# A change to a kernel

A Trainium2 kernel in raw Bass. Each change is traced through the code before it is run; then its result is given, and at the end why.

## The inputs

From the reference program:

~~~python
D_MODEL = 1024
BATCH = 1
SEQ = 256
DEPTH = 2
MEM_LEN = 256
HEAD_DIM = 128
A_HEADS = 8
B_HEADS = 8
A_WIDTH = A_HEADS * HEAD_DIM
B_WIDTH = B_HEADS * HEAD_DIM
EVEN_WIDTH = A_WIDTH + B_WIDTH
EVEN_IN = 3 * A_WIDTH + 3 * B_WIDTH + EVEN_WIDTH
C_WIDTH = D_MODEL
C_BLOCKS = 8
C_BLOCK_DIM = C_WIDTH // C_BLOCKS
CONV_WIDTH = 4
RG_C = 8.0
D_HEADS = 8
D_WIDTH = D_HEADS * HEAD_DIM
ODD_WIDTH = C_WIDTH + D_WIDTH
ODD_IN = C_WIDTH + 3 * D_WIDTH + ODD_WIDTH
HGRN_CHUNK = 32
RET_CHUNK = 64
MOBA_BLOCK = 256
MOBA_TOPK = 3
MOBA_QCHUNK = 16
ROPE_THETA = 500000.0
ROPE_DIM = HEAD_DIM // 4
RET_THETA = 10000.0
XA_HEADS = 4
XA_HEAD_DIM = 128
XA_WIDTH = XA_HEADS * XA_HEAD_DIM
N_EVEN = (DEPTH + 1) // 2
N_ODD = DEPTH // 2
EPS = 1e-6
kernel_name = 'hybrid_hgrn2_moba_rglru_retention'
~~~

The reference program's inputs, by name, type and shape:

~~~text
x: float32 [1, 256, 1024]
mem: float32 [1, 256, 1024]
positions: int32 [1, 256]
hgrn_lb_logits: float32 [3, 1024]
ev_norm: float32 [1, 1024]
ev_w_in: float32 [1, 1024, 8192]
ev_hgrn_gain: float32 [1, 1024]
ev_w_out: float32 [1, 2048, 1024]
od_norm: float32 [1, 1024]
od_w_in: float32 [1, 1024, 6144]
od_conv_w: float32 [1, 4, 1024]
od_conv_b: float32 [1, 1024]
od_rg_wa: float32 [1, 8, 128, 128]
od_rg_ba: float32 [1, 1024]
od_rg_wx: float32 [1, 8, 128, 128]
od_rg_bx: float32 [1, 1024]
od_rg_lambda: float32 [1, 1024]
od_ret_gain: float32 [1, 1024]
od_ret_bias: float32 [1, 1024]
od_w_out: float32 [1, 2048, 1024]
xa_norm: float32 [2, 1024]
xa_mem_norm: float32 [2, 1024]
xa_wq: float32 [2, 1024, 512]
xa_wkv: float32 [2, 1024, 1024]
xa_wo: float32 [2, 512, 1024]
final_norm: float32 [1024]
~~~

## The kernel

This version passes the check below. Parts that the changes do not touch are left out, as marked.

~~~python
from contextlib import ExitStack
import numpy as np
import concourse.bass as bass
from concourse import mybir
F32 = mybir.dt.float32
F32R = mybir.dt.float32r
I32 = mybir.dt.int32
ALU = mybir.AluOpType
ACT = mybir.ActivationFunctionType
AX_X = mybir.AxisListType.X
P = 128
S = 256
D = 1024
KC = D // P
T = S // P
# ... lines 16 to 60 left out
def hybrid_trunk(nc, I, out):
    with ExitStack() as ctx:
        def sb(name, shape, dt=F32):
            return ctx.enter_context(nc.sbuf_tensor(name, shape, dt))
        def sem(name):
            return ctx.enter_context(nc.semaphore(name))
        raw = sb("raw_weights", [P, 2, 4096])
        w_hi = sb("w_hi", [P, 4, 1024], F32R)
        w_lo = sb("w_lo", [P, 4, 1024], F32R)
        xT_hi = sb("xT_hi", [P, KC, S], F32R)
        xT_lo = sb("xT_lo", [P, KC, S], F32R)
        y_hi = sb("y_hi", [P, 2 * KC, S], F32R)
        y_lo = sb("y_lo", [P, 2 * KC, S], F32R)
        x_sb = sb("x_residual", [P, T, D])
        memT = sb("memT", [P, KC, S])
        W = sb("work", [P, 6, 1024])
        v_sb = sb("v_rows", [P, T, 512])
        zs = sb("z_silu", [P, 4, S])
        att = sb("att", [P, 4, 3 * P])
        junk = sb("junk", [P, 1024])
        shared = sb("shared_rows", [P, 2048])
        prm_rows = sb("prm_rows", [P, 2, P])
        prm = sb("prm", [P, N_ROWS])
        const = sb("const", [P, N_CONST])
        ident = sb("ident", [P, P])
        avg = sb("avg", [P, P])
        v_sum = sb("v_sum", [P, T, 4, 1])
# ... lines 88 to 97 left out
        lbp = sb("lbp", [P, 6, KC])
        soft = sb("soft", [P, 8, KC])
        st = sb("stats", [P, 64])
        def wview(i, n=1):
            return W[:, i:i + n, :].rearrange("p a b -> p (a b)")
        mem_rows = shared[:, :].rearrange("p (t d) -> p t d", t=T)
        rg_w = shared[:, :].rearrange("p (m h c) -> p m h c", m=4, h=4)
# ... lines 105 to 111 stand in the diff
        first_landed = [sem(f"first_landed{q}") for q in range(4)]
        w_landed = [sem(f"w_landed{i}") for i in range(2)]
        hi_ready = sem("hi_ready")
        lo_ready = sem("lo_ready")
        quarter_used = sem("quarter_used")
        bank_free = [sem(f"bank_free{i}") for i in range(4)]
        x_landed = [sem(f"x_landed{t}") for t in range(T)]
        a_squared = sem("a_squared")
        mem_landed = sem("mem_landed")
        gain_landed = sem("gain_landed")
# ... lines 122 to 126 left out
        masks_filled = sem("masks_filled")
        masks_ready = sem("masks_ready")
        prm_turned = sem("prm_turned")
        prm_ready = sem("prm_ready")
        lb_max = sem("lb_max")
        lb_exp = sem("lb_exp")
        soft_abs = sem("soft_abs")
        soft_exp = sem("soft_exp")
# ... lines 135 to 148 stand in the diff
        normed = sem("normed")
        turned = sem("turned")
        memT_ready = sem("memT_ready")
        xT_hi_ready = sem("xT_hi_ready")
        xT_lo_ready = sem("xT_lo_ready")
# ... lines 154 to 158 left out
        v_ready = sem("v_ready")
# ... lines 160 to 162 left out
        f_sig = sem("f_sig")
# ... lines 164 to 205 left out
        def blocks(i):
            return W[:, i, :].rearrange("p (h t) -> p h t", h=4)
        def pairs(i):
            return W[:, i, :].rearrange("p (h r c) -> p h r c", h=4, r=4)
        def param(name, k):
            c = PARAM_AT[name] + k
            return prm[:, c:c + 1]
# ... lines 213 to 233 left out
        def raw_quarter(n, q):
            kind = SLABS[n][2]
            r = raw[:, n % 2, :]
            if kind == "F":
                return r.rearrange("p (k c) -> p k c", k=KC)[:, :, P * q:P * q + P]
            if kind == "T":
                return r.rearrange("p (k c) -> p k c", k=KC)[:, 2 * q:2 * q + 2, :]
            return r.rearrange("p (k c) -> p k c", k=4)[:, 2 * (q % 2):2 * (q % 2) + 2,
                                                        512 * (q // 2):512 * (q // 2) + 512]
        def ring_quarter(ring, n, q):
            return ring[:, q, :].rearrange("p (k c) -> p k c", k=KC if SLABS[n][2] == "F" else 2)
        def bank(n, u, half=0):
            return proj[2 * ((TURN[n] + half) % 2) + u]
        def free_of(n, u, half=0):
            return bank_free[2 * ((TURN[n] + half) % 2) + u]
        def filled(eng, n, u, half=0):
            kind = SLABS[n][2]
            eng.wait_ge(quarter_used, 4 * n + (2 * u + 2 if kind == "F" else 2 * half + 2 if kind == "W" else 4))
# ... lines 252 to 261 left out
        def _(sp):
            for t in range(T):
                sp.dma_start(x_sb[:, t, :], I["x"][0][P * t:P * t + P, :]).then_inc(x_landed[t], 16)
            def first_quarter(q):
                sp.dma_start(raw_quarter(0, q), dram_slab(0)[:, :, P * q:P * q + P]).then_inc(first_landed[q], 16)
            for q in range(4):
                first_quarter(q)
            for n in range(1, NSLAB):
                if n == 2:
                    sp.dma_start(const[:], I["shape_constants"]).then_inc(pos_landed, 16)
                    sp.dma_start(memT[:, 0, :].bitcast(I32), I["positions"].broadcast_to([P, S])).then_inc(pos_landed, 16)
                if n >= 2:
                    sp.wait_ge(lo_ready, 4 * (n - 1))
                if n == slab("B", "z", 0):
                    sp.dma_start(mem_rows, I["mem"][0].rearrange("(t p) d -> p t d", p=P)).then_inc(mem_landed, 16)
# ... lines 277 to 283 left out
            sp.wait_ge(turned, 4 * 5)
            sp.dma_start(fgain, I["final_norm"].rearrange("(a d) -> a d", a=1).broadcast_to([P, D])
                         ).then_inc(fgain_landed, 16)
            sp.wait_ge(fin_ready, 1)
            sp.dma_start(out[0][0:P, :], x_sb[:, 0, :]).then_inc(out_landed, 16)
            sp.wait_ge(fin_ready, 2)
            sp.dma_start(out[0][P:S, 0:512], x_sb[:, 1, 0:512]).then_inc(out_landed, 16)
            sp.wait_ge(out_landed, 16 * 3)
        @block.gpsimd
        def _(pool):
            pool.memset(ident[:], 0.0)
            pool.drain()
            pool.affine_select(out=ident[:], in_=ident[:], compare_op=ALU.not_equal, fill=1.0, base=0,
# ... lines 297 to 306 stand in the diff
                       src.rearrange("a (k p) -> (a k) p", p=P) if len(src.shape) == 2 else
                       src.rearrange("a b (k p) -> (a b k) p", p=P))
# ... lines 309 to 321 stand in the diff
                      allow_small_or_imprecise_dtypes=True)
            pool.drain()
            for c in (0, 2 * P):
# ... lines 325 to 330 left out
            pool.drain().then_inc(masks_ready, 1)
            def y_low(i):
                G = i % 4
                pool.wait_ge(y_hi_ready, i + 1 + 2 * (i >= 4))
                pool.tensor_tensor(y_lo[:, 4 * G:4 * G + 4, :], y_src(i), y_hi[:, 4 * G:4 * G + 4, :].bitcast(F32),
                                   ALU.subtract).then_inc(y_lo_ready, 1)
            def keys_carried(g):
# ... lines 338 to 346 left out
                pool.tensor_tensor(pairs(1)[:, :, 0:4:2, :], pairs(0)[:, :, 0:4:2, :],
                                   f[:, :, 1:8:4, :].broadcast_to([P, 4, 2, 64]), ALU.mult)
# ... lines 349 to 351 left out
            def rg_products(g):
                pool.wait_ge(igate_ready, g + 1)
                xf = conv_out(g)
                pool.tensor_tensor(blocks(4), blocks(4), xf, ALU.mult)
                pool.wait_ge(decay_ready, g + 1)
                pool.drain()
                pool.tensor_tensor(xf, blocks(5), blocks(5), ALU.mult).then_inc(a_squared, 1)
# ... lines 359 to 369 left out
        def _(act):
            def ahead(n, q):
                n, q = divmod(4 * n + q + 3, 4)
                if n >= NSLAB:
                    return
                if n == 0:
                    act.wait_ge(first_landed[q], 16)
                elif q == 0:
                    act.wait_ge(w_landed[n % 2], 16 * ((n + 1) // 2))
                if n >= 1:
# ... lines 380 to 394 stand in the diff
                    if k % 2 == 0:
                        act.wait_ge(turned, j0 + k // 2 + 1)
                    act.activation(xT_hi[:, k, :], head[k // 2][:, S * (k % 2):S * (k % 2) + S], ACT.Copy,
                                   scale=param(gain, gk + k)).then_inc(xT_hi_ready, 1)
            def mn_high(layer):
                for k in range(KC):
                    act.activation(y_hi[:, k, :], memT[:, k, :], ACT.Copy,
                                   scale=param("xa_mem_norm", KC * layer + k)).then_inc(mn_hi_ready, 1)
            def silu(n):
                i = {"A": 0, "B": 2, "C": 4, "D": 6}[SLABS[n][0]] + SLABS[n][3]
                filled(act, n, 1)
                if i:
                    act.wait_ge(y_ready, i)
                for u in range(2):
                    act.activation(zs[:, 2 * u:2 * u + 2, :], bank(n, u)[:].rearrange("p (h t) -> p h t", h=2),
                                   ACT.Silu).then_inc(z_ready, 1)
                act.drain().then_inc(free_of(n, 0), 1)
                act.nop().then_inc(free_of(n, 1), 1)
            def copy_bank(n, u, dst, s):
                filled(act, n, u)
                act.activation(dst, bank(n, u)[:], ACT.Copy).then_inc(s, 1)
                act.drain().then_inc(free_of(n, u), 1)
# ... lines 417 to 460 stand in the diff
            act.activation(soft[:, 2, :], soft[:, 1, :], ACT.Exp, scale=-1.0).then_inc(soft_exp, 1)
            def squares_a(g):
                for u in range(2):
                    act.wait_ge(o_psum, 2 * g + u + 1)
                    act.activation(W[:, 5, 512 * u:512 * u + 512], head[u][:], ACT.Square).then_inc(o_square, 1)
            def rstd_a(g):
                for u in range(2):
                    act.wait_ge(ms_psum, 2 * g + u + 1)
                    act.activation(W[:, 5, 512 * u:512 * u + 512], head[2 + u][:], ACT.Ln, bias=st[:, 60:61])
# ... lines 470 to 483 stand in the diff
                    ahead(f, 0)
                    silu(slab("A", "z", 0))
                ahead(f, 1)
                ahead(f, 2)
                forget_gate(f, g, 0)
                ahead(f, 3)
                ahead(i, 0)
# ... lines 491 to 498 stand in the diff
                    rstd_a(0)
                ahead(i, 2)
                ahead(i, 3)
                act.wait_ge(b_ready, g + 1)
                act.activation(wview(0), wview(2), ACT.Exp, scale=-1.0).then_inc(exps_ready, 1)
# ... lines 504 to 513 stand in the diff
                ahead(q, 2)
                ahead(q, 3)
# ... lines 516 to 523 left out
            def softmax_exp(i, h, moba):
                act.wait_ge(row_max, i)
                for t in range(T):
# ... lines 527 to 531 left out
                    src = pr if moba else head[h][:, 256 * t:256 * t + 256]
                    act.activation(pr, src, ACT.Exp, bias=st[:, 24 + c:25 + c], scale=SCALE,
                                   accum_out=st[:, 32 + c:33 + c]).then_inc(probs, 1)
            def stage_b(g):
# ... lines 536 to 566 left out
                if g:
                    for j in range(4):
                        act.wait_ge(turned, 4 + j + 1)
                        act.activation(memT[:, 2 * j:2 * j + 2, :], head[j][:].rearrange("p (k t) -> p k t", k=2),
                                       ACT.Copy).then_inc(memT_ready, 1)
# ... lines 572 to 585 left out
            def cross_high(layer, u):
                act.wait_ge(o_psum, 8 + 2 * layer + (4 if layer else 0) + u + 1)
                act.activation(y_hi[:, KC + 2 * u:KC + 2 * u + 2, :], head[u][:].rearrange("p (h t) -> p h t", h=2),
                               ACT.Copy).then_inc(y_hi_ready, 1)
            def cross(layer):
# ... lines 591 to 611 left out
                def query(h):
                    act.wait_ge(quarter_used, 4 * nq + h + 1)
                    act.activation(blocks(0)[:, h, :], bank(nq, h % 2, h // 2)[:, 0:S], ACT.Copy).then_inc(q_rows, 1)
                    act.drain().then_inc(free_of(nq, h % 2, h // 2), 1)
# ... lines 616 to 726 left out
            def decays(g):
# ... lines 728 to 730 left out
                for h in range(4):
                    act.activation(blocks(5)[:, h, :], blocks(3)[:, h, :], ACT.Exp,
                                   scale=soft[:, 7, 4 * g + h:4 * g + h + 1])
            def tanhs(g):
                act.drain()
                for h in range(4):
                    last = act.activation(blocks(3)[:, h, :], blocks(3)[:, h, :], ACT.Tanh,
                                          scale=soft[:, 6, 4 * g + h:4 * g + h + 1])
                last.then_inc(decay_ready, 1)
            def root_c(g):
                act.wait_ge(one_minus, g + 1)
                act.activation(wview(3), wview(3), ACT.Sqrt).then_inc(root_ready, 1)
            def stage_c(g):
                cx, z = slab("C", "x", g), slab("C", "z", g)
                cxp = wview(0, 2)[:, 0:4 * (S + 3)].rearrange("p (h t) -> p h t", h=4)
                def rows(u):
# ... lines 747 to 749 left out
                    act.activation(cxp[:, 2 * u:2 * u + 2, 3:S + 3], bank(cx, u)[:].rearrange("p (h t) -> p h t", h=2),
                                   ACT.Copy).then_inc(cx_ready, 1)
                    act.drain().then_inc(free_of(cx, u), 1)
# ... lines 753 to 775 left out
            def rstd_d(g):
# ... lines 777 to 780 left out
                act.activation(wview(4), wview(4), ACT.Exp, scale=-0.5).then_inc(o_rstd, 1)
            def dm(g, h):
# ... lines 783 to 785 left out
                act.activation(dmask[:, h, :], dist[:], ACT.Exp, scale=const[:, C_LOG_G + i:C_LOG_G + i + 1],
                               bias=st[:, 61:62]).then_inc(dmask_ready, 1)
# ... lines 788 to 793 left out
            def stage_d(g):
# ... lines 795 to 843 left out
                for u in range(2):
                    act.wait_ge(o_psum, 10 + 2 * g + u + 1)
                    act.activation(W[:, 5, 512 * u:512 * u + 512], head[u][:], ACT.Square).then_inc(o_square, 1)
# ... lines 847 to 857 left out
            for t in range(T):
                act.wait_ge(x_added, 15 + t)
                act.drain()
                act.activation(junk[:, 0:512], x_sb[:, t, 512:1024], ACT.Square, accum_out=st[:, 2 + t:3 + t])
                act.drain()
                act.activation(st[:, 6 + t:7 + t], st[:, 2 + t:3 + t], ACT.Sqrt, scale=1.0 / D,
                               bias=st[:, 4 + t:5 + t]).then_inc(last_root, 1)
            act.wait_ge(last_rstd, 1)
            act.activation(x_sb[:, 1, 512:1024], W[:, 3, 512:1024], ACT.Copy, scale=st[:, 9:10]).then_inc(fin_act, 1)
            act.wait_ge(fin_act, 1)
            act.dma_start(out[0][P:S, 512:1024], x_sb[:, 1, 512:1024]).then_inc(out_landed, 16)
        @block.vector
        def _(dve):
            def ahead(n, q):
                n, q = divmod(4 * n + q + 3, 4)
                if n >= NSLAB:
                    return
                dve.wait_ge(hi_ready, 4 * n + q + 1)
                dve.tensor_tensor(ring_quarter(w_lo, n, q), raw_quarter(n, q),
                                  ring_quarter(w_hi, n, q).bitcast(F32), ALU.subtract).then_inc(lo_ready, 1)
            def rstd(i):
                dve.wait_ge(sumsq, 2 * (i + 1))
                dve.tensor_tensor(st[:, 4:6], st[:, 0:2], st[:, 2:4], ALU.add)
                dve.drain()
                dve.tensor_scalar(st[:, 4:6], st[:, 4:6], 1.0 / D, EPS, ALU.mult, ALU.add)
                dve.drain()
# ... lines 884 to 890 stand in the diff
                                                 st[:, 6 + t:7 + t], None, ALU.mult)
                    last.then_inc(normed, 1)
            def xT_low(i, gain, gk):
                for k in range(KC):
                    dve.wait_ge(xT_hi_ready, KC * i + k - k % 2 + 2)
                    dve.scalar_tensor_tensor(out=xT_lo[:, k, :], in0=head[k // 2][:, S * (k % 2):S * (k % 2) + S],
                                             scalar=param(gain, gk + k), in1=xT_hi[:, k, :].bitcast(F32),
                                             op0=ALU.mult, op1=ALU.subtract).then_inc(xT_lo_ready, 1)
            def mn_low(layer, use, ks):
                for k in ks:
                    dve.wait_ge(mn_hi_ready, KC * use + k + 1)
                    dve.scalar_tensor_tensor(out=y_lo[:, k, :], in0=memT[:, k, :],
                                             scalar=param("xa_mem_norm", KC * layer + k),
                                             in1=y_hi[:, k, :].bitcast(F32),
                                             op0=ALU.mult, op1=ALU.subtract).then_inc(mn_lo_ready, 1)
            def add_turn(n, c, half=0):
                for t in range(T):
                    if t == 0 and n == NSLAB - 1 and half == 1:
                        dve.wait_ge(first_tile_filled, 1)
                    else:
                        filled(dve, n, t, half)
                    dve.tensor_tensor(x_sb[:, t, 512 * c:512 * c + 512], bank(n, t, half)[:],
                                      x_sb[:, t, 512 * c:512 * c + 512], ALU.add).then_inc(x_added, 1)
                dve.drain().then_inc(free_of(n, 0, half), 1)
                dve.nop().then_inc(free_of(n, 1, half), 1)
            dve.memset(st[:, 60:61], EPS)
            dve.memset(st[:, 61:62], float(np.log(SCALE)))
            dve.memset(st[:, 2:4], 0.0)
            dve.memset(seen_f[:], 1.0)
            dve.memset(causal[:], 0.0)
            dve.memset(scan_mask[:], 1.0)
            dve.memset(att[:], 0.0)
# ... lines 923 to 948 stand in the diff
                "p (j k) -> p j k", j=3)
            dve.tensor_tensor(lbp[:, 3, :], lg[:, 0, :], lg[:, 1, :], ALU.max)
# ... lines 951 to 953 left out
            for j in range(3):
                last = dve.tensor_tensor(lbp[:, j, :], lg[:, j, :], lbp[:, 3, :], ALU.subtract)
# ... lines 956 to 965 left out
            dve.reciprocal(lbp[:, 3, :], lbp[:, 3, :])
            dve.drain()
            dve.tensor_tensor(lbp[:, 4, :], lbp[:, 0, :], lbp[:, 3, :], ALU.mult)
            dve.drain()
            dve.tensor_scalar(lbp[:, 5, :], lbp[:, 4, :], -1.0, 1.0, ALU.mult, ALU.add)
            def angles():
                pos = memT[:, 1, :]
                ang = trig
                kk = memT[:, 2:4, :]
                dve.wait_ge(pos_landed, 32)
                dve.tensor_copy(pos, memT[:, 0, :].bitcast(I32))
# ... lines 977 to 982 left out
                dve.tensor_scalar(kk, sn, float(1 / (2 * np.pi)), ROUND, ALU.mult, ALU.add)
                dve.drain()
                dve.tensor_scalar(kk, kk, ROUND, None, ALU.subtract)
# ... lines 986 to 989 left out
                dve.tensor_scalar(cs, sn, float(np.pi / 2), None, ALU.add)
                dve.drain()
                dve.tensor_scalar(kk, cs, float(np.pi), -2 * float(np.pi), ALU.is_gt, ALU.mult)
# ... lines 993 to 1023 left out
            def forget(g, u):
                dve.wait_ge(f_sig, 2 * g + u + 1)
                for h in (2 * u, 2 * u + 1):
                    dve.tensor_scalar(blocks(0)[:, h, :], blocks(0)[:, h, :], lbp[:, 5, 4 * g + h:4 * g + h + 1],
                                      lbp[:, 4, 4 * g + h:4 * g + h + 1], ALU.mult, ALU.add)
            def gated_a(g):
                dve.wait_ge(o_rstd, g + 1)
                dve.wait_ge(z_ready, 2 * (g + 1))
                for h in range(4):
                    dve.scalar_tensor_tensor(out=blocks(4)[:, h, :], in0=head[h // 2][:, S * (h % 2):S * (h % 2) + S],
                                             scalar=param("ev_hgrn_gain", 4 * g + h), in1=blocks(5)[:, h, :],
# ... lines 1035 to 1078 stand in the diff
                dve.tensor_tensor_scan(wview(2), scan_mask[:], wview(0), 0.0, ALU.mult, ALU.add)
                dve.drain()
                b = W[:, 2, :].rearrange("p (h c s) -> p h c s", h=4, c=NCH)
                dve.tensor_copy(chunk_sum[:], b[:, :, :, HGRN_CHUNK - 1:HGRN_CHUNK])
                dve.drain()
                for h in range(4):
                    last = dve.tensor_tensor(b[:, h, 0:NCH:2, :], b[:, h, 0:NCH:2, :],
                                             chunk_sum[:, h, 0:NCH:2, :].broadcast_to([P, NCH // 2, HGRN_CHUNK]),
                                             ALU.subtract)
# ... lines 1088 to 1099 left out
                for u in range(2):
                    filled(dve, q, u)
                    dve.tensor_tensor(W[:, 4, 512 * u:512 * u + 512], bank(q, u)[:], W[:, 3, 512 * u:512 * u + 512],
# ... lines 1103 to 1105 left out
                dve.drain().then_inc(free_of(q, 0), 1)
                dve.nop().then_inc(free_of(q, 1), 1)
# ... lines 1108 to 1117 left out
                if g == 0:
                    dve.wait_ge(masks_ready, 2)
                for h in range(4):
                    dve.wait_ge(att_psum, 4 * g + h + 1)
                    dve.copy_predicated(att[:, h, :], seen[:], head[h][:, 0:3 * P]).then_inc(att_ready, 1)
# ... lines 1123 to 1139 left out
            def softmax_max(i, h, moba):
                dve.wait_ge(scores, i)
                if moba:
                    for t in range(T):
# ... lines 1144 to 1146 left out
                        dve.tensor_tensor_reduce(out=sc, in0=head[h][:, a:b], in1=causal[:, a:b], scale=1.0,
                                                 scalar=3 * NEG, op0=ALU.add, op1=ALU.max,
                                                 accum_out=st[:, 16 + c:17 + c])
# ... lines 1150 to 1172 left out
            def stage_b(g):
# ... lines 1174 to 1196 left out
                if g == 0:
                    dve.wait_ge(masks_ready, 3)
# ... lines 1199 to 1343 left out
            def rope_full(n, u, w, done, i):
                dve.wait_ge(halves_swapped, i)
                src = bank(n, u)[:].rearrange("p (h t) -> p h t", h=2)
                dst = blocks(w)[:, 2 * u:2 * u + 2, :]
# ... lines 1348 to 1350 left out
                dve.drain().then_inc(free_of(n, u), 1)
                dve.tensor_tensor(dst, dst, tmp, ALU.add).then_inc(done, 1)
# ... lines 1353 to 1367 left out
            def decayed(g, hs):
                for h in hs:
# ... lines 1370 to 1372 left out
                    dve.tensor_tensor(att[:, h, :], head[h][:, 0:384], dmask[:, h, :], ALU.mult).then_inc(att_ready, 1)
            def centred_rows(n, t):
# ... lines 1375 to 1378 left out
                dve.scalar_tensor_tensor(out=v_sb[:, t, :].rearrange("p (h d) -> p h d", h=4),
                                         in0=v_sum[:, t, :, :].broadcast_to([P, 4, P]), scalar=-1.0 / P, in1=src,
                                         op0=ALU.mult, op1=ALU.add).then_inc(v_ready, 1)
                dve.drain().then_inc(free_of(n, t), 1)
# ... lines 1383 to 1413 left out
            def times_gain(c, t):
                dve.tensor_tensor(W[:, 2 + t, 512 * c:512 * c + 512], x_sb[:, t, 512 * c:512 * c + 512],
                                  fgain[:, 512 * c:512 * c + 512], ALU.mult)
            def add_last(t):
                if t == 0:
                    dve.wait_ge(first_tile_filled, 1)
                else:
                    filled(dve, NSLAB - 1, 1, 1)
                dve.tensor_tensor(x_sb[:, t, 512:1024], bank(NSLAB - 1, t, 1)[:], x_sb[:, t, 512:1024], ALU.add
# ... lines 1423 to 1426 left out
                last = dve.reciprocal(st[:, 8 + t:9 + t], st[:, 6 + t:7 + t])
# ... lines 1428 to 1431 left out
                dve.tensor_scalar(x_sb[:, t, 0:c], W[:, 2 + t, 0:c], st[:, 8 + t:9 + t], None, ALU.mult
# ... lines 1433 to 1437 left out
            out_stage("OUT1", 1, 2)
            cross(1)
            add_turn(slab("XA1", "o"), 0, 0)
# ... lines 1441 to 1447 stand in the diff
        @block.tensor
        def _(pe):
# ... lines 1450 to 1465 stand in the diff
                        take_bank(n, u, half)
                else:
# ... lines 1468 to 1485 stand in the diff
            def quarter_t(n, q, x_hi, x_lo, k0, half=0, start=True, stop=True):
                first = start and (q % 2 == 0 if SLABS[n][2] == "W" else q == 0)
                final = stop and (q % 2 == 1 if SLABS[n][2] == "W" else q == 3)
# ... lines 1489 to 1495 stand in the diff
                    tok = slice(P * t, P * t + P)
# ... lines 1497 to 1507 stand in the diff
                for q in (2, 3):
                    split_ready(n, q)
                for t in range(T):
                    take_bank(n, t, 1)
                    dst = bank(n, t, 1)[:]
                    tok = slice(P * t, P * t + P)
                    for q in (2, 3):
                        wh, wl = ring_quarter(w_hi, n, q), ring_quarter(w_lo, n, q)
                        for k in range(2):
                            kc = KC + 2 * (q % 2) + k
                            pe.matmul(dst, y_hi[:, kc, tok], wh[:, k, :], start=(q == 2 and k == 0), stop=False)
                            pe.matmul(dst, y_lo[:, kc, tok], wh[:, k, :], start=False, stop=False)
                            last = pe.matmul(dst, y_hi[:, kc, tok], wl[:, k, :], start=False,
# ... lines 1521 to 1523 left out
                last.then_inc(quarter_used, 2)
            def slab_f(n, qs=range(4), x=(xT_hi, xT_lo), norm=None):
                for q in qs:
                    quarter_f(n, q, x[0], x[1], norm=norm if q == 0 else None)
            def slab_t(n, qs=range(4), x=(xT_hi, xT_lo), k0=0, start=True, stop=True):
                for q in qs:
                    quarter_t(n, q, x[0], x[1], k0 + 2 * q, start=start, stop=stop)
            def turn_rows(src, norm, ks=range(KC)):
                for k in ks:
                    if k % 4 == 0:
                        pe.wait_ge(normed, 2 * norm + k // 4 - 1)
                    for t in range(T):
                        last = pe.transpose(head[k // 2][:, S * (k % 2) + P * t:S * (k % 2) + P * t + P],
                                            src[:, t, P * k:P * k + P], ident[:])
                    if k % 2:
                        last.then_inc(turned, 1)
            def warm_up(n):
                for _ in range(n):
# ... lines 1542 to 1571 stand in the diff
                    last = values_out(h, [(0, 0, S, att[:, h, 0:S]), (1, P, P, att[:, h, S:3 * P])])
                    if h % 2:
                        last.then_inc(o_psum, 1)
            def mean_square_a(g):
                for u in range(2):
                    pe.wait_ge(o_square, 2 * g + u + 1)
                    pe.matmul(head[2 + u][:], avg[:], W[:, 5, 512 * u:512 * u + 512], start=True, stop=True
                              ).then_inc(ms_psum, 1)
            def stage_a(g):
                f, q, i, z = (slab("A", c, g) for c in "fqiz")
                if g:
                    slab_f(f, [0])
                    mean_square_a(0)
                    slab_f(f, [1, 2, 3])
                    slab_t(i)
# ... lines 1587 to 1594 stand in the diff
                if g:
                    pe.wait_ge(y_ready, g)
                for h in range(4):
                    for t in range(T):
                        c = S * h + P * t
                        pe.matmul(head[h][:, S * t:S * t + P], W[:, 0, c:c + P], W[:, 4, c:c + P],
                                  start=True, stop=True)
                slab_f(z, [1])
                pe.wait_ge(k_carried, g + 1)
                pe.wait_ge(q_carried, g + 1)
                for h in range(4):
                    for t in range(T):
                        pe.matmul(head[h][0:64, S * t + 64:S * t + P], pairs(1)[:, h, 2 * t, :],
                                  pairs(1)[:, h, 2 * t + 1, :], start=True, stop=True)
                for h in range(4):
                    c = S * h
                    pe.matmul(head[h][:, P:S], W[:, 2, c:c + P], W[:, 2, c + P:c + S], start=True, stop=True
                              ).then_inc(att_psum, 1)
                slab_f(z, [2, 3])
                pe.wait_ge(v_ready, 2 * g + 2)
                pe.wait_ge(att_ready, 4 * g + 4)
                out_a(g)
            def values_out(h, spans):
                dst = head[h // 2][:, S * (h % 2):S * (h % 2) + S]
                for j, (t, a, w, src) in enumerate(spans):
                    last = pe.matmul(dst[:, a:a + w], v_sb[:, t, P * h:P * h + P], src, start=(j == 0),
# ... lines 1621 to 1629 left out
            def out_b(g):
                pe.wait_ge(v_ready, 4 + 2 * g + 2)
# ... lines 1632 to 1686 left out
            def cross(layer):
# ... lines 1688 to 1737 left out
                if layer == 0:
# ... lines 1739 to 1743 left out
                    pe.wait_ge(v_ready, 10)
                    for h in range(4):
                        values(h)
                else:
                    pe.wait_ge(v_ready, 16)
# ... lines 1749 to 1793 left out
            def stage_d(g):
# ... lines 1795 to 1811 left out
                pe.wait_ge(v_ready, 10 + 2 * g + 2)
# ... lines 1813 to 1854 left out
~~~

## The check

Each version is built for the chip and then run in the instruction-level simulator with its race detector on. The run must end, and the outputs must be finite and agree with the reference within bounds. A version can fail by a data race, a semaphore race, a deadlock, NaN or inf, wrong values, a read of memory that it has not written, or a refusal by the build. The simulator fills memory that was never written with NaN and refuses most reads of bytes that still belong to an earlier tile. The race detector takes semaphore waits and drains, with what follows from them, as order. Queue order serves between TensorE's matmuls and transposes, except in the row-tile case below; on another engine it does not order a compute instruction's write after an earlier compute instruction's read, whatever the distance. It also counts as data races, when nothing orders them, two engines on one PSUM bank and 32-partition quadrant, reads included; two matmuls from different row tiles of one tiling mode into one bank and quadrant; and two Pool instructions in which different Q7 cores both read or both write the same 16 partitions, the cores being counted from each operand's start partition. A wait on an engine's compute instruction covers its earlier compute instructions. Most reads of SBUF or PSUM bytes last written under another tensor's name are refused, padding included.

## Change 1, to the kernel above

~~~diff
--- before.py
+++ after.py
@@ -105,7 +105,6 @@
         late_row = shared[:, 0:1024]
         rope_tmp = junk[:, :].rearrange("p (h t) -> p h t", h=4)
         fgain = wview(1)
-        rstd_row = memT[:, 4, :]
         kx = scan_mask[:, :].rearrange("p (h t) -> p h t", h=4)
         proj = [ctx.enter_context(nc.psum_tensor(f"proj{i}", [P, 512], F32)) for i in range(4)]
         head = [ctx.enter_context(nc.psum_tensor(f"head{i}", [P, 512], F32)) for i in range(4)]
@@ -135,14 +134,9 @@
         soft_ready = sem("soft_ready")
         angles_ready = sem("angles_ready")
         trig_ready = sem("trig_ready")
-        x_turned = sem("x_turned")
-        raw_hi_ready = sem("raw_hi_ready")
-        raw_lo_ready = sem("raw_lo_ready")
         first_lo = sem("first_lo")
-        diag_ready = sem("diag_ready")
-        rstd_psum = sem("rstd_psum")
-        rstd_copied = sem("rstd_copied")
-        f_scaled = sem("f_scaled")
+        row_root = sem("row_root")
+        row_normed = sem("row_normed")
         sumsq = sem("sumsq")
         inv_ready = sem("inv_ready")
         rstd_ready = sem("rstd_ready")
@@ -297,10 +291,6 @@
                                pattern=[[-1, P]], channel_multiplier=1)
             pool.memset(avg[:], 1.0 / P)
             pool.drain().then_inc(masks_ready, 1)
-            def first_low():
-                pool.wait_ge(hi_ready, 1)
-                pool.tensor_tensor(ring_quarter(w_lo, 0, 0), raw_quarter(0, 0), ring_quarter(w_hi, 0, 0).bitcast(F32),
-                                   ALU.subtract).then_inc(first_lo, 1)
             for name, rows in PARAM_ROWS[1:]:
                 src = I[name]
                 src = (src.rearrange("(k p) -> k p", p=P) if len(src.shape) == 1 else
@@ -309,13 +299,15 @@
                 r = PARAM_AT[name]
                 t = r // P
                 pool.dma_start(prm_rows[r - P * t:r - P * t + rows, t, :], src).then_inc(prm_landed, 16)
+            pool.wait_ge(hi_ready, 1)
+            pool.tensor_tensor(ring_quarter(w_lo, 0, 0), raw_quarter(0, 0), ring_quarter(w_hi, 0, 0).bitcast(F32),
+                               ALU.subtract).then_inc(first_lo, 1)
             pool.wait_ge(masks_filled, 1)
             for c in (0, 2 * P):
                 pool.affine_select(out=seen_f[:, c:c + P], in_=seen_f[:, c:c + P], compare_op=ALU.is_ge, fill=0.0,
                                    base=0, pattern=[[1, P]], channel_multiplier=-1)
             pool.drain()
             pool.tensor_copy(seen[:], seen_f[:]).then_inc(masks_ready, 1)
-            first_low()
             pool.iota(dist[:, 0:S], pattern=[[1, S]], base=0, channel_multiplier=-1,
                       allow_small_or_imprecise_dtypes=True)
             pool.iota(dist[:, S:3 * P], pattern=[[1, P]], base=0, channel_multiplier=-1,
@@ -380,15 +372,15 @@
                     act.wait_ge(quarter_used, 4 * (n - 1) + q + 1)
                 act.activation(ring_quarter(w_hi, n, q), raw_quarter(n, q), ACT.Copy).then_inc(hi_ready, 1)
             def square_half(i, src, c):
-                if i and c == 0:
-                    act.wait_ge(inv_ready, i)
+                if i > 1 and c == 0:
+                    act.wait_ge(inv_ready, i - 1)
                 for t in range(T):
                     act.drain()
                     last = act.activation(junk[:, 0:512], src[:, t, 512 * c:512 * c + 512], ACT.Square,
                                           accum_out=st[:, 2 * c + t:2 * c + t + 1])
                 last.then_inc(sumsq, 1)
             def root(i):
-                act.wait_ge(inv_ready, i + 1)
+                act.wait_ge(inv_ready, i)
                 act.activation(st[:, 6:8], st[:, 4:6], ACT.Sqrt).then_inc(rstd_ready, 1)
             def xT_high(i, j0, gain, gk):
                 for k in range(KC):
@@ -417,44 +409,34 @@
             def v_rows(n):
                 for t in range(T):
                     copy_bank(n, t, v_sb[:, t, :], v_ready)
-            def scaled_v_rows(n):
-                for t in range(T):
-                    filled(act, n, t)
-                    act.activation(v_sb[:, t, :], bank(n, t)[:], ACT.Copy, scale=st[:, 6 + t:7 + t]).then_inc(v_ready, 1)
-                    act.drain().then_inc(free_of(n, t), 1)
-            def raw_high(ks):
-                for k in ks:
-                    if k % 2 == 0:
-                        act.wait_ge(x_turned, k // 2 + 1)
-                    act.activation(y_hi[:, k, :], head[k // 2][:, S * (k % 2):S * (k % 2) + S], ACT.Copy,
-                                   scale=param("ev_norm", k)).then_inc(raw_hi_ready, 1)
             def y_high(i):
                 G = i % 4
                 act.wait_ge(y_ready, i + 1)
                 act.activation(y_hi[:, 4 * G:4 * G + 4, :], y_src(i), ACT.Copy).then_inc(y_hi_ready, 1)
-            def square_row(t):
+            def row_factor(t):
                 act.wait_ge(x_landed[t], 16)
                 act.drain()
-                act.activation(junk[:], x_sb[:, t, :], ACT.Square, accum_out=st[:, t:t + 1]).then_inc(sumsq, 1)
+                act.activation(junk[:], x_sb[:, t, :], ACT.Square, accum_out=st[:, t:t + 1])
+                act.drain()
+                act.activation(st[:, 4 + t:5 + t], st[:, t:t + 1], ACT.Sqrt, scale=1.0 / D,
+                               bias=st[:, 60:61]).then_inc(row_root, 1)
             act.dma_start(prm_rows[0:KC, 0, :], I["ev_norm"].rearrange("a (k p) -> (a k) p", p=P)
                           ).then_inc(gain_landed, 16)
             act.preload_act_table(ACT.Sqrt)
-            square_row(0)
+            act.wait_ge(masks_filled, 1)
+            row_factor(0)
+            row_factor(1)
             act.wait_ge(prm_turned, 1)
             act.activation(prm[:, 0:KC], proj[2][:, 0:KC], ACT.Copy).then_inc(prm_ready, 1)
+            ahead(-1, 1)
             act.drain()
-            raw_high(range(0, 2))
-            ahead(-1, 1)
-            raw_high(range(2, 8))
+            xT_high(0, 0, "ev_norm", 0)
             ahead(-1, 2)
             ahead(-1, 3)
-            square_row(1)
-            root(0)
             ahead(slab("A", "f", 0), 0)
+            act.preload_act_table(ACT.Exp)
             act.wait_ge(prm_turned, 2)
             act.activation(prm[:, KC:], proj[2][:, KC:N_ROWS], ACT.Copy).then_inc(prm_ready, 1)
-            act.wait_ge(rstd_psum, 1)
-            act.activation(rstd_row, proj[3][:, 0:S], ACT.Copy).then_inc(rstd_copied, 1)
             act.wait_ge(lb_max, 1)
             act.activation(lbp[:, 0:3, :], lbp[:, 0:3, :], ACT.Exp).then_inc(lb_exp, 1)
             act.wait_ge(soft_abs, 1)
@@ -470,14 +452,9 @@
                 act.drain()
                 act.activation(wview(5), wview(5), ACT.Exp, scale=-0.5).then_inc(o_rstd, 1)
             def forget_gate(f, g, u):
-                if g == 0:
-                    act.wait_ge(f_scaled, u + 1)
-                    act.activation(W[:, 0, 512 * u:512 * u + 512], W[:, 0, 512 * u:512 * u + 512], ACT.Sigmoid
-                                   ).then_inc(f_sig, 1)
-                else:
-                    filled(act, f, u)
-                    act.activation(W[:, 0, 512 * u:512 * u + 512], bank(f, u)[:], ACT.Sigmoid).then_inc(f_sig, 1)
-                    act.drain().then_inc(free_of(f, u), 1)
+                filled(act, f, u)
+                act.activation(W[:, 0, 512 * u:512 * u + 512], bank(f, u)[:], ACT.Sigmoid).then_inc(f_sig, 1)
+                act.drain().then_inc(free_of(f, u), 1)
             def stage_a(g):
                 f, q, i, z = (slab("A", c, g) for c in "fqiz")
                 if g:
@@ -491,8 +468,6 @@
                 forget_gate(f, g, 1)
                 act.preload_act_table_set("natural_log_exp_and_others")
                 ahead(i, 1)
-                if g == 0:
-                    xT_high(0, 0, "ev_norm", 0)
                 act.wait_ge(f_ready, g + 1)
                 act.activation(wview(0), wview(0), ACT.Ln).then_inc(lnf_ready, 1)
                 if g:
@@ -504,10 +479,7 @@
                 act.activation(chunk_decay[:], chunk_sum[:], ACT.Exp).then_inc(exps_ready, 1)
                 act.activation(wview(3), wview(2), ACT.Exp).then_inc(exps_ready, 1)
                 ahead(q, 0)
-                if g:
-                    v_rows(i)
-                else:
-                    scaled_v_rows(i)
+                v_rows(i)
                 ahead(q, 1)
                 if g:
                     y_high(0)
@@ -884,7 +856,7 @@
                 dve.reciprocal(st[:, 4:6], st[:, 4:6]).then_inc(inv_ready, 1)
                 dve.wait_ge(rstd_ready, i + 1)
             def norm_rows(i, src, dst):
-                rstd(i)
+                rstd(i - 1)
                 for c in range(2):
                     for t in range(T):
                         last = dve.tensor_scalar(dst[:, t, 512 * c:512 * c + 512], src[:, t, 512 * c:512 * c + 512],
@@ -923,26 +895,20 @@
             dve.drain()
             dve.memset(scan_mask[:].rearrange("p (c s) -> p c s", s=HGRN_CHUNK)[:, :, 0:1], 0.0)
             dve.drain().then_inc(masks_filled, 1)
-            def raw_low(ks):
-                for k in ks:
-                    dve.wait_ge(raw_hi_ready, k - k % 2 + 2)
-                    dve.scalar_tensor_tensor(out=y_lo[:, k, :], in0=head[k // 2][:, S * (k % 2):S * (k % 2) + S],
-                                             scalar=param("ev_norm", k), in1=y_hi[:, k, :].bitcast(F32),
-                                             op0=ALU.mult, op1=ALU.subtract).then_inc(raw_lo_ready, 1)
+            for t in range(T):
+                dve.wait_ge(row_root, t + 1)
+                dve.reciprocal(st[:, 6 + t:7 + t], st[:, 4 + t:5 + t])
+                dve.drain()
+                for c in range(2):
+                    dve.tensor_scalar(mem_rows[:, t, 512 * c:512 * c + 512], x_sb[:, t, 512 * c:512 * c + 512],
+                                      st[:, 6 + t:7 + t], None, ALU.mult).then_inc(row_normed, 1)
             dve.wait_ge(prm_ready, 1)
-            raw_low(range(KC))
+            xT_low(0, "ev_norm", 0)
             dve.wait_ge(first_lo, 1)
             dve.wait_ge(hi_ready, 2)
             dve.tensor_tensor(ring_quarter(w_lo, 0, 1), raw_quarter(0, 1), ring_quarter(w_hi, 0, 1).bitcast(F32),
                               ALU.subtract).then_inc(lo_ready, 2)
             ahead(-1, 3)
-            rstd(0)
-            diag = memT[:, 5, :]
-            dve.wait_ge(masks_ready, 1)
-            for t in range(T):
-                last = dve.tensor_scalar(diag[:, P * t:P * t + P], ident[:], st[:, 6 + t:7 + t], float(P),
-                                         ALU.mult, ALU.mult)
-            last.then_inc(diag_ready, 1)
             ahead(slab("A", "f", 0), 0)
             dve.wait_ge(prm_ready, 2)
             lg = prm[:, PARAM_AT["hgrn_lb_logits"]:PARAM_AT["hgrn_lb_logits"] + 3 * KC].rearrange(
@@ -1035,44 +1001,20 @@
                                              op0=ALU.mult, op1=ALU.mult)
                 dve.drain()
                 dve.tensor_tensor(blocks(4), blocks(4), zs[:], ALU.mult).then_inc(y_ready, 1)
-            def scale_turned(b):
-                dve.wait_ge(rstd_copied, 1)
-                two = head[b][:].rearrange("p (k t) -> p k t", k=2)
-                dve.tensor_tensor(two, two, memT[:, 4:5, :].broadcast_to([P, 2, S]), ALU.mult).then_inc(turned, 1)
-            def scaled_f(f, u):
-                dve.wait_ge(rstd_copied, 1)
-                filled(dve, f, u)
-                dve.tensor_tensor(blocks(0)[:, 2 * u:2 * u + 2, :], bank(f, u)[:].rearrange("p (h t) -> p h t", h=2),
-                                  memT[:, 4:5, :].broadcast_to([P, 2, S]), ALU.mult).then_inc(f_scaled, 1)
-                dve.drain().then_inc(free_of(f, u), 1)
             def stage_a(g):
                 f, q, i, z = (slab("A", c, g) for c in "fqiz")
                 if g:
                     ahead(f, 0)
                     sign_trig()
-                    ahead(f, 1)
-                    ahead(f, 2)
-                    forget(g, 0)
-                    ahead(f, 3)
-                    ahead(i, 0)
-                else:
-                    scaled_f(f, 0)
-                    ahead(f, 1)
-                    scale_turned(0)
-                    ahead(f, 2)
-                    forget(g, 0)
-                    scale_turned(1)
-                    ahead(f, 3)
-                    scaled_f(f, 1)
-                    scale_turned(2)
-                    ahead(i, 0)
-                    scale_turned(3)
+                ahead(f, 1)
+                ahead(f, 2)
+                forget(g, 0)
+                ahead(f, 3)
+                ahead(i, 0)
                 forget(g, 1)
                 dve.drain()
                 dve.tensor_scalar(wview(1), wview(0), -1.0, 1.0, ALU.mult, ALU.add).then_inc(f_ready, 1)
                 ahead(i, 1)
-                if g == 0:
-                    xT_low(0, "ev_norm", 0)
                 if g == 0:
                     ahead(i, 2)
                 dve.wait_ge(lnf_ready, g + 1)
@@ -1441,7 +1383,7 @@
             dve.wait_ge(fgain_landed, 16)
             for t in range(T):
                 times_gain(0, t)
-            dve.wait_ge(sumsq, 11)
+            dve.wait_ge(sumsq, 9)
             dve.tensor_scalar(st[:, 4:6], st[:, 0:2], 1.0 / D, EPS, ALU.mult, ALU.add).then_inc(first_half_ms, 1)
             for t in range(T):
                 add_last(t)
@@ -1450,16 +1392,11 @@
             def split_ready(n, q):
                 pe.wait_ge(hi_ready, 4 * n + q + 1)
                 pe.wait_ge(lo_ready, 4 * n + q + 1)
-            def low_ready(n, q):
-                if (n, q) == (0, 0):
-                    pe.wait_ge(first_lo, 1)
-                else:
-                    pe.wait_ge(lo_ready, 4 * n + q + 1)
             def take_bank(n, u, half=0):
                 before = (TURN[n] + half) // 2
                 if before >= 1:
                     pe.wait_ge(free_of(n, u, half), before)
-            def quarter_f(n, q, x_hi=xT_hi, x_lo=xT_lo, norm=None, four_banks=False, raw_x=False, ks=range(KC)):
+            def quarter_f(n, q, x_hi=xT_hi, x_lo=xT_lo, norm=None, four_banks=False, ks=range(KC)):
                 if four_banks:
                     u, half, col = q % 2, q // 2, 0
                     if ks[0] == 0:
@@ -1468,18 +1405,14 @@
                     u, half, col = q // 2, 0, S * (q % 2)
                     if q % 2 == 0:
                         take_bank(n, u)
-                pe.wait_ge(hi_ready, 4 * n + q + 1)
+                split_ready(n, q)
                 dst = bank(n, u, half)[:, col:col + S]
                 wh, wl = ring_quarter(w_hi, n, q), ring_quarter(w_lo, n, q)
                 for k in ks:
                     if norm is not None:
                         pe.wait_ge(xT_lo_ready, KC * norm + k + 1)
-                    if raw_x:
-                        pe.wait_ge(raw_lo_ready, k + 1)
                     pe.matmul(dst, wh[:, k, :], x_hi[:, k, :], start=(k == 0), stop=False)
                     pe.matmul(dst, wh[:, k, :], x_lo[:, k, :], start=False, stop=False)
-                low_ready(n, q)
-                for k in ks:
                     last = pe.matmul(dst, wl[:, k, :], x_hi[:, k, :], start=False, stop=(k == KC - 1))
                 if ks[-1] == KC - 1:
                     last.then_inc(quarter_used, 1)
@@ -1489,7 +1422,7 @@
                 if first:
                     for t in range(T):
                         take_bank(n, t, half)
-                pe.wait_ge(hi_ready, 4 * n + q + 1)
+                split_ready(n, q)
                 wh, wl = ring_quarter(w_hi, n, q), ring_quarter(w_lo, n, q)
                 for t in range(T):
                     dst = bank(n, t, half)[:]
@@ -1497,11 +1430,6 @@
                     for k in range(2):
                         pe.matmul(dst, x_hi[:, k0 + k, tok], wh[:, k, :], start=first and k == 0, stop=False)
                         pe.matmul(dst, x_lo[:, k0 + k, tok], wh[:, k, :], start=False, stop=False)
-                low_ready(n, q)
-                for t in range(T):
-                    dst = bank(n, t, half)[:]
-                    tok = slice(P * t, P * t + P)
-                    for k in range(2):
                         last = pe.matmul(dst, x_hi[:, k0 + k, tok], wl[:, k, :], start=False, stop=final and k == 1)
                 last.then_inc(quarter_used, 1)
             def last_half(n):
@@ -1542,30 +1470,40 @@
                     pe.matmul(proj[3][:, 0:P], ident[:], ident[:], start=True, stop=True)
             pe.wait_ge(masks_ready, 1)
             warm_up(6)
+            pe.wait_ge(gain_landed, 16)
+            pe.transpose(proj[2][:, 0:KC], prm_rows[0:KC, 0, :], ident[0:KC, 0:KC]).then_inc(prm_turned, 1)
             for t in range(T):
-                pe.wait_ge(x_landed[t], 16)
                 for k in range(KC):
+                    if k % 4 == 0:
+                        pe.wait_ge(row_normed, 2 * t + k // 4 + 1)
                     last = pe.transpose(head[k // 2][:, S * (k % 2) + P * t:S * (k % 2) + P * t + P],
-                                        x_sb[:, t, P * k:P * k + P], ident[:])
+                                        mem_rows[:, t, P * k:P * k + P], ident[:])
                     if t and k % 2:
-                        last.then_inc(x_turned, 1)
-                if t == 0:
-                    pe.wait_ge(gain_landed, 16)
-                    pe.transpose(proj[2][:, 0:KC], prm_rows[0:KC, 0, :], ident[0:KC, 0:KC]).then_inc(prm_turned, 1)
+                        last.then_inc(turned, 1)
+            def first_quarter_products(n):
+                take_bank(n, 0)
+                pe.wait_ge(hi_ready, 1)
+                dst = bank(n, 0)[:, 0:S]
+                wh, wl = ring_quarter(w_hi, n, 0), ring_quarter(w_lo, n, 0)
+                for k in range(KC):
+                    pe.wait_ge(xT_lo_ready, k + 1)
+                    pe.matmul(dst, wh[:, k, :], xT_hi[:, k, :], start=(k == 0), stop=False)
+                    pe.matmul(dst, wh[:, k, :], xT_lo[:, k, :], start=False, stop=False)
+                pe.wait_ge(first_lo, 1)
+                for k in range(KC):
+                    last = pe.matmul(dst, wl[:, k, :], xT_hi[:, k, :], start=False, stop=(k == KC - 1))
+                last.then_inc(quarter_used, 1)
             def first_slab(n):
-                warm_up(16)
-                quarter_f(n, 0, y_hi, y_lo, raw_x=True)
-                quarter_f(n, 1, y_hi, y_lo)
+                warm_up(10)
+                first_quarter_products(n)
+                slab_f(n, [1])
                 pe.wait_ge(prm_ready, 1)
                 pe.wait_ge(prm_landed, 16 * (len(PARAM_ROWS) - 1))
                 pe.transpose(proj[2][:, 0:P], prm_rows[:, 0, :], ident[:])
                 pe.transpose(proj[2][:, P:N_ROWS], prm_rows[0:N_ROWS - P, 1, :], ident[0:N_ROWS - P, 0:N_ROWS - P]
                              ).then_inc(prm_turned, 1)
-                pe.wait_ge(diag_ready, 1)
-                pe.matmul(proj[3][:, 0:S], avg[:], memT[:, 5, :], start=True, stop=True).then_inc(rstd_psum, 1)
-                slab_f(n, [2, 3], x=(y_hi, y_lo))
+                slab_f(n, [2, 3])
                 pe.wait_ge(prm_ready, 2)
-                pe.wait_ge(rstd_copied, 1)
             def out_a(g):
                 for h in range(4):
                     pe.wait_ge(att_ready, 4 * g + h + 1)
@@ -1587,8 +1525,8 @@
                     slab_f(q)
                 else:
                     first_slab(f)
-                    slab_t(i, x=(y_hi, y_lo))
-                    slab_f(q, norm=0)
+                    slab_t(i)
+                    slab_f(q)
                 slab_f(z, [0])
                 pe.wait_ge(kinv_ready, g + 1)
                 pe.wait_ge(qdec_ready, 2 * g + 2)
~~~

### Trace

1. The diff, hunk by hunk:
- `rstd_row` (memT row 4) goes. Eight semaphores go; `row_root` and `row_normed` arrive.
- Pool: the `first_lo` subtraction into `w_lo` quarter 0 moves ahead of `masks_filled`.
- ACT: `square_half` and `root` waits drop by one; the scaled V and raw-x helpers go; `square_row` becomes `row_factor` (junk, st columns 0, 1, 4, 5); the prologue is reordered; `forget_gate` always reads the bank; `v_rows` serves both g.
- DVE: `norm_rows` calls `rstd(i - 1)`; the prologue normalises x into `mem_rows` (shared); `diag`, `scaled_f` and `scale_turned` go; the `sumsq` wait goes from 11 to 9.
- PE: `low_ready` goes, with `split_ready` up front in `quarter_f` and `quarter_t`; transposes read `mem_rows`; `first_quarter_products` is new; proj[3] no longer holds the row factor.

2. `row_factor` on ACT. For t=0: `wait_ge(x_landed[0], 16)`, drain, Square with `accum_out=st[:, 0:1]`, drain, Sqrt into st[4] with `bias=st[:, 60:61]`. Is the bias written? DVE memsets column 60 before `dve.drain().then_inc(masks_filled, 1)`, and ACT executes `act.wait_ge(masks_filled, 1)` first. The accumulator is read after a drain. The second trip rewrites junk after its own drain. The value is sqrt(ss/D + EPS), as needed.

3. DVE row loop. `wait_ge(row_root, t + 1)`, reciprocal st[4+t] to st[6+t], drain, two `tensor_scalar` writes of 512 columns. The Trainium skill warns that a VectorE statistic used as the next scalar operand is stale without a wait or an intervening operation; the `dve.drain()` stands there. x_sb bytes are ordered through ACT's `x_landed` wait before `row_root`. All operands are fp32 in SBUF on all partitions.

4. PE transposes. `row_normed` gets 2 per t, 4 in all. Waits are 1 and 2 for t=0 (k=0, 4), and 3 and 4 for t=1. Columns 128k to 128k+127 with k<4 lie in half 0, so the count matches the bytes. `turned` rises at t=1 for k=1, 3, 5, 7: 4 increments, as the four `scale_turned` calls gave, so later `turned` waits (4+j+1 and 4*5) keep their meaning.

5. Could ACT or DVE meet PE in a head bank? `xT_high(0, 0, ...)` waits `turned` 1 at k=0. That increment sits on t=1, k=1, after which PE has moved to head[1]. DVE `xT_low(0)` at k=0 waits `xT_hi_ready` 2, so ACT has left head[0]; at k=7 it waits 8. Each bank is passed PE, ACT, DVE in turn. PE next writes head in the attention scores, after `xT_lo_ready` 8 in the first quarter. The bank rule holds.

6. Parameter columns. ACT writes `prm[:, 0:KC]`, then `ahead(-1, 1)`, `act.drain()`, `xT_high`: scale is drained. DVE waits `prm_ready` 1. PE's source `prm_rows[0:KC, 0, :]` waits `gain_landed` 16. The second transpose into proj[2] waits `prm_ready` 1 and all `prm_landed`; before the next slab PE waits `prm_ready` 2.

7. Does the prologue deadlock? ACT waits `masks_filled` (DVE memsets, no upstream), then `row_root` is its own, then `prm_turned` 1: PE needs `masks_ready` 1 and the gain DMA only. `ahead(-1, 1)` is divmod(0,4) = (0,0), giving `hi_ready` 1; Pool's moved subtraction waits exactly that and nothing upstream needs Pool's later masks. DVE then waits `first_lo` 1, `hi_ready` 2, adds 2 to `lo_ready`, and does (0,2) and (0,3): 3, 4. ACT issues (0,1), (0,2), (0,3) before `prm_turned` 2. PE quarter 1 waits hi 2 and lo 2, then the second transpose, then quarter 2 with 3 and 3 and quarter 3 with 4 and 4. No cycle.

8. `split_ready` up front: could `lo_ready` depend on the high products? The only increment in a quarter, `quarter_used`, sits on the last matmul, so nothing observes the earlier ones. Accumulation starts at k=0 and stops at the wl product of k=7; in `quarter_t` it likewise starts at a wh product and stops at a wl product, per t. Quarter 1's start clears has_written bits over the bank, by the Trainium skill's PSUM page, but quarter 0's group is closed by then, and its data stays.

9. Stage A, g=0. ACT `ahead(f, 1)` is (1,0) and waits `quarter_used` 1; (1,1) waits 2; `forget_gate` u=0 waits 2 and frees proj once after a drain, one increment per bank as before. DVE (1,0) waits `hi_ready` 5, then `forget(0, 0)` waits `f_sig` 1. ACT `ahead(i, 1)` waits `quarter_used` 5, which PE gives once `lo_ready` is 5. DVE `ahead(i, 2)` precedes its `lnf_ready` wait, but ACT does Ln after `f_ready`, already signalled by DVE; no cycle. V and f no longer need row scaling, since xT is normalised; `v_ready` still gains 2.

10. Statistics indices. `sumsq` lost 2 increments. Norm 1 now runs `rstd(0)`: `sumsq` 2, `inv_ready` 1, `rstd_ready` 1; `root(1)` waits `inv_ready` 1. For i=2, `square_half` waits `inv_ready` 1, after the add has read st[0:4]. For i=1 no wait is made: the earlier reader of st[0:2] is ACT's own Sqrt, and `act.drain()` heads the loop. st[2:4] has the DVE memset ordered by `masks_filled`. st[4:6] is read by the reciprocals and drained before `rstd(0)` writes it. st[6:8] is rewritten by `root(1)` only after DVE's `inv_ready`. The end count: four norms times 2 plus 1 is 9, against 10 plus 1 before.

11. Shared memory reuse. The `mem_rows` DMA at slab B z waits `lo_ready` 4*(n-1). DVE increments after `xT_low`, which waits `xT_hi_ready`, hence `turned` 4, hence every transpose. So both writes and reads of the x rows precede it. Other uses of shared lie in left-out lines, so an early one cannot be ruled in. memT rows 4 and 5 and the early use of y_hi and y_lo only lose accesses.

12. Slot reuse: SP's slab 2 load overwrites raw slot 0 after `lo_ready` 4. Pool's read of raw quarter 0 is covered, because DVE waited `first_lo` before its first increment.

13. No fault was met. The riskiest new access is DVE's write of normalised x into `shared` with the PE transposes that follow; `row_normed` closes the read and the `turned`, `xT_hi_ready`, `lo_ready` chain closes the later overwrite. The forecast is a pass, with left-out uses of the renumbered counters as the remaining doubt.

Verdict before the run: it passes the check (chance of passing: 88 in 100).

### Result

The version failed with a data race.

~~~text
RaceCondition: Single-core race (core 0)
READ(lbp) without proper synchronization with prior op WRITE(lbp) which is DVE instruction #37, but this READ is only synchronized with DVE instructions through #36.
Prior Instruction I-1316 : DVE TensorScalarPtr out=[dt.float32@lbp_set+40:[[48, 128], [1, 8]]] in=[dt.float32@lbp_set+32:[[48, 128], [1, 8]], -1, 1] op0=AluOpType.mult reverse0=False op1=AluOpType.add reverse1=False apply_transpose=False is_tensor_scalar_addr=False is_scalar_tensor_tensor=False is_tensor_tensor_scan=False negate_second_output=False 
Current Instruction I-1322 : DVE TensorScalarPtr wait:S[f_sig]>=1 out=[dt.float32@work_set:[[6144, 128], [1, 256]]] in=[dt.float32@work_set:[[6144, 128], [1, 256]], dt.float32@lbp_set+40:[[48, 128], [1, 1]], dt.float32@lbp_set+32:[[48, 128], [1, 1]]] op0=AluOpType.mult reverse0=False op1=AluOpType.add reverse1=False apply_transpose=False is_tensor_scalar_addr=False is_scalar_tensor_tensor=False is_tensor_tensor_scan=False negate_second_output=False 
~~~

## Trying a fix

The message sets two DVE instructions against each other. The prior one, #37, writes `lbp_set+40`, which is `lbp[:, 5, :]`, from `lbp[:, 4, :]` at `+32`. The current one is the first `tensor_scalar` of `forget(0, 0)`: it waits `f_sig` 1 and reads `+40` and `+32` as scalar operands, yet is ordered only through #36. `f_sig` comes from ACT and implies nothing about #37. The printed `dve.drain()` stands before the write of row 5, and `ahead(f, 1)` and `ahead(f, 2)` add none. The old branch for g=0 began with `scaled_f(f, 0)`, whose closing `dve.drain()` covered row 5 by accident. Deleting that call set the race off. A repair has to finish row 5 before `forget`. A drain directly after the producer does so for all readers, including `forget(0, 1)`, without bringing the row scaling back.

~~~diff
--- before.py
+++ after.py
@@ -935,4 +935,5 @@
             dve.drain()
             dve.tensor_scalar(lbp[:, 5, :], lbp[:, 4, :], -1.0, 1.0, ALU.mult, ALU.add)
+            dve.drain()
             def angles():
                 pos = memT[:, 1, :]
~~~

The drain follows #37, so every later read of `lbp` rows 4 and 5 is ordered behind their writes. It raises no semaphore and takes no memory, so no count or space total moves, and it waits only for DVE work already issued, so it adds no deadlock. The remaining risk is a second fault hidden by the first: another access that relied on the deleted helpers, or a left-out use of `shared` or of the renumbered statistics counters. Chance of passing: 88 in 100.

The patched version passed the check.

The pass confirms that the one drain closes the reported race and that no second failure stood behind it in the simulator; the patched version was not run on a chip. The patch cures the fault and keeps every part of the change. A drain before `forget(g, 0)` would be another place, but a stage later than the writer.

## Why change 1 failed

The deciding rule is the check's: waits and drains count as order, and DVE queue order does not.

On a chip, the Trainium skill's VectorE page measured a stale `[P,1]` scalar only between consecutive operations, and says one intervening DVE operation removes it. Two subtractions intervene here, so the chip is likely unharmed and only the checker objects. That is a measurement, not a guarantee, and was not run for this kernel.

The trace in hindsight. Step 9 fell short by what it leaves out. It says "DVE (1,0) waits `hi_ready` 5, then `forget(0, 0)` waits `f_sig` 1", skips the (1,1) subtraction of `ahead(f, 2)`, and never asks who wrote the scalars `lbp[:, 5, ...]` and `lbp[:, 4, ...]`.

Step 1 notes that `scaled_f` and `scale_turned` go, but no step lists the drain that went with `scaled_f`. Both ends were printed. Following `f_sig` back would have shown that it needs `quarter_used` 2, hence `lo_ready` 2, which DVE signals before the lbp chain starts. ACT's earlier wait on `lb_max` reaches into that chain, but to a signal given before row 5 is written. ACT also waits `soft_abs`, whose signal stands in left-out lines; the message shows that it does not cover #37.

Step 3 did check for this hazard in the new row loop, but the test was not carried to the removed block. Step 1 also miscounts: the diff removes seven semaphores, not eight, which has no bearing on the race. Step 13's "No fault was met" is false, since the race on row 5 was there. The forecast of a pass placed its doubt in left-out uses of the counters; the patched version passed with those counters as the change left them.

To carry over. When a change removes a DVE block containing a drain, list the earlier DVE reads and writes that this drain ordered, and find what still orders each one before the next access that conflicts with it. A wait on another engine's semaphore helps only if its chain includes a completion signal from the earlier DVE instruction itself or from a later DVE instruction.
